# A change to a kernel

A Trainium2 kernel in Tile. Each change is traced through the code before it is run; then its result is given, and at the end why.

## The inputs

From the reference program:

~~~python
D_MODEL = 1024
BATCH = 1
SEQ = 256
DEPTH = 2
GRID_W = 64
CTX_LEN = 256
HEAD_DIM = 64
N_BRANCH = 4
BRANCH_W = 256
MLA_HEADS = 4
MLA_NOPE = 64
MLA_ROPE = 32
MLA_V = 64
MLA_Q_RANK = 256
MLA_KV_RANK = 256
ML_HEADS = 4
ML_HEAD_DIM = 64
ML_CHUNK = 128
WG_HEADS = 4
WG_KV_HEADS = 2
WINDOW = 128
Q_BLOCK = 128
FN_GROUPS = 4
FN_GROUP_W = 64
D_FF = 2816
ROPE_BASE = 10000.0
EPS = 1e-6
IN_SPLITS = (MLA_Q_RANK, MLA_KV_RANK, MLA_ROPE,
             ML_HEADS * ML_HEAD_DIM, ML_HEADS * ML_HEAD_DIM, ML_HEADS * ML_HEAD_DIM, ML_HEADS * ML_HEAD_DIM, 4 * ML_HEADS,
             WG_HEADS * HEAD_DIM, WG_KV_HEADS * HEAD_DIM, WG_KV_HEADS * HEAD_DIM,
             FN_GROUPS * FN_GROUP_W)
D_IN = sum(IN_SPLITS)
kernel_name = "hybrid_dit_mla_mlstm_swa_fnet"
_drawn_inputs = setup_inputs
def setup_inputs(seed: int = 0) -> dict:
    key = jax.random.key(seed)
    ks = jax.random.split(key, 32)
    f32 = jnp.float32
    L, D = DEPTH, D_MODEL
    def nrm(k, shape, scale=1.0):
        return jax.random.normal(k, shape, f32) * scale
    def gain(k, shape):
        return 1.0 + nrm(k, shape, 0.05)
    f_bias = jnp.linspace(3.0, 6.0, ML_HEADS, dtype=f32)
    b_ml_gates = jnp.concatenate([
        nrm(ks[14], (L, ML_HEADS), 0.1),
        f_bias + nrm(ks[15], (L, ML_HEADS), 0.1),
        nrm(ks[16], (L, ML_HEADS), 0.1),
        f_bias + nrm(ks[17], (L, ML_HEADS), 0.1)], axis=-1)
    return {
        "x": nrm(ks[0], (BATCH, SEQ, D)),
        "c": nrm(ks[1], (BATCH, D)),
        "ctx": nrm(ks[2], (BATCH, CTX_LEN, D)),
        "c_ctx": nrm(ks[3], (D,)),
        "w_mod": nrm(ks[4], (L, D, 6 * D), 0.5 * D ** -0.5),
        "b_mod": nrm(ks[5], (L, 6 * D), 0.02),
        "g_pre_mix": gain(ks[6], (L, D)),
        "g_post_mix": gain(ks[7], (L, D)),
        "g_pre_ffn": gain(ks[8], (L, D)),
        "g_post_ffn": gain(ks[9], (L, D)),
        "w_in": nrm(ks[10], (L, D, D_IN), D ** -0.5),
        "g_qa": gain(ks[11], (L, MLA_Q_RANK)),
        "w_uq": nrm(ks[12], (L, MLA_Q_RANK, MLA_HEADS * (MLA_NOPE + MLA_ROPE)), MLA_Q_RANK ** -0.5),
        "g_kva": gain(ks[13], (L, MLA_KV_RANK)),
        "w_ukv": nrm(ks[18], (L, MLA_KV_RANK, MLA_HEADS * (MLA_NOPE + MLA_V)), MLA_KV_RANK ** -0.5),
        "w_ml_conv": nrm(ks[19], (L, 3, 2 * ML_HEADS * ML_HEAD_DIM), 3 ** -0.5),
        "b_ml_gates": b_ml_gates,
        "wg_sink": nrm(ks[20], (L, WG_HEADS), 0.5),
        "w_gate": nrm(ks[21], (L, N_BRANCH, D, D), D ** -0.5),
        "b_gate": nrm(ks[22], (L, N_BRANCH, D), 0.02),
        "w_branch": nrm(ks[23], (L, N_BRANCH, BRANCH_W, D), BRANCH_W ** -0.5),
        "w_out": nrm(ks[24], (L, D, D), D ** -0.5),
        "w_up": nrm(ks[25], (L, D, 2 * D_FF), D ** -0.5),
        "w_ffn_conv": nrm(ks[26], (L, 3, D_FF), 3 ** -0.5),
        "b_ffn_conv": nrm(ks[27], (L, D_FF), 0.02),
        "w_down": nrm(ks[28], (L, D_FF, D), D_FF ** -0.5),
    }
def setup_inputs(seed=0):
    import zlib
    import numpy as np
    out = dict(_drawn_inputs(seed))
    spreads = {}
    factors = {'g_post_ffn': 2.732,
     'g_qa': 8.0,
     'g_kva': 8.0,
     'wg_sink': 8.0,
     'b_gate': 8.0,
     'b_ffn_conv': 7.67}
    for name, (base, spread) in spreads.items():
        noise = np.random.default_rng([zlib.crc32(name.encode()), seed]).standard_normal(out[name].shape)
        drawn = base * np.exp(spread * noise) if base else spread * noise
        out[name] = jnp.asarray(drawn.astype(out[name].dtype))
    for name, factor in factors.items():
        out[name] = (out[name] * factor).astype(out[name].dtype)
    return out
~~~

## The kernel

This version passes the check below. Parts that the changes do not touch are left out, as marked.

~~~python
from contextlib import ExitStack, nullcontext
import numpy as np
import concourse.bass as bass
import concourse.tile as tile
from concourse import mybir
from concourse._compat import with_exitstack
F32 = mybir.dt.float32
F32R = mybir.dt.float32r
BF16 = mybir.dt.bfloat16
I32 = mybir.dt.int32
AF = mybir.ActivationFunctionType
ALU = mybir.AluOpType
AX = mybir.AxisListType
D = 1024
KT = D // 128
SEQ = 256
CTX = 256
T = CTX + SEQ
NT = T // 128
L = 2
D_FF = 2816
NF = D_FF // 128
GRID_W = 64
EPS = 1e-6
BIG = 1e30
MLA_SCALE = 96.0 ** -0.5
WG_SCALE = 0.125
V_BMOD, V_GPRE, V_GPOST, V_GPREF, V_GPOSTF = 0, 48, 56, 64, 72
V_GQA, V_GKVA, V_MLCONV, V_BGATE = 80, 82, 84, 96
V_FCONV, V_FB, V_MLB, V_SINK, V_N = 128, 194, 216, 232, 236
C_ID, C_ONE, C_DFT, C_CC, C_CS = 0, 128, 256, 768, 896
C_WCOS, C_WSIN, C_MCOS, C_MSIN = 1024, 1280, 1536, 1792
C_TU, C_TL, C_K = 2048, 2176, 2304
C_MASK, C_N = 2304, 2816
WMAX = 1024
FG = (8, 7, 7)
NA, NB = 432, 256
KA, KB = 2, 4
AHEAD = 2
# ... lines 40 to 55 left out
    def tables(nf):
        inv = (np.float32(10000.0) ** (-np.arange(nf, dtype=np.float32) / np.float32(nf))).astype(np.float32)
        cos, sin = [], []
        for pos in (row, col):
            a = (inv[:, None] * pos[None, :]).astype(np.float32)
            cos += [np.cos(a.astype(np.float64))] * 2
            sin += [-np.sin(a.astype(np.float64)), np.sin(a.astype(np.float64))]
        return np.concatenate(cos), np.concatenate(sin)
# ... lines 64 to 77 left out
def fm(a):
    return np.swapaxes(a.reshape(a.shape[:-1] + (-1, 128)), -1, -2)
def tiles_fm(w):
    l, k, m = w.shape
    return w.reshape(l, k // 128, 128, m // 128, 128).transpose(0, 3, 2, 1, 4).reshape(l, m // 128, 128, -1)
def pack(x, c, ctx, c_ctx, w_mod, b_mod, g_pre_mix, g_post_mix, g_pre_ffn, g_post_ffn,
         w_in, g_qa, w_uq, g_kva, w_ukv, w_ml_conv, b_ml_gates, wg_sink,
         w_gate, b_gate, w_branch, w_out, w_up, w_ffn_conv, b_ffn_conv, w_down):
    A = {}
# ... lines 87 to 109 left out
        A[n] = t.reshape(L, KT, 128, -1).transpose(0, 2, 1, 3).reshape(L, 128, -1)
# ... lines 111 to 123 left out
    up = tiles_fm(w_up).reshape(L, 2, NF, 128, 1024)
# ... lines 125 to 127 left out
class Net:
    def __init__(self, ctx, tc, A, dbg=None):
        self.tc, self.nc, self.A, self.dbg = tc, tc.nc, A, dbg
        pool = lambda n, **k: ctx.enter_context(tc.tile_pool(name=n, **k))
        self.cp = pool("cp", bufs=1)
        self.wp = pool("wp", bufs=3)
        self.up = pool("up", bufs=16)
        self.hp = pool("hp", bufs=16)
        self.tp = pool("tp", bufs=6)
        self.sp = pool("sp", bufs=3)
        self.dp = pool("dp", bufs=2, space=bass.MemoryType.DRAM)
        self.ps = pool("ps", bufs=4, space=bass.MemoryType.PSUM)
        self.n = 0
    def nm(self, s):
        self.n += 1
        return f"{s}_{self.n}"
    def u(self, shape, dt=F32):
        return self.up.tile([128] + list(shape), dt, tag="u", name=self.nm("u"))
    def t2(self, shape, dt=F32, tag="t2", bufs=None):
        tag = {"kwg": "kr", "P": "pp", "PT": "pp", "ytm": "pp", "dg": "pp", "yt": "pp", "cv": "pp"}.get(tag, tag)
        bufs = {"t2": 8, "rs": 2, "kr": 2, "pp": 5, "tg": 2}[tag]
        return self.tp.tile([128] + list(shape), dt, tag=tag, name=self.nm(tag), bufs=bufs)
    def sm(self, shape, tag, dt=F32, bufs=3):
        return self.sp.tile([128] + list(shape), dt, tag=tag, name=self.nm(tag), bufs=bufs)
    def pg(self, shape):
        return self.ps.tile([128] + list(shape), F32, tag="g", name=self.nm("pg"), bufs=3)
    def pa(self, shape):
        return self.ps.tile([128] + list(shape), F32, tag="a", name=self.nm("pa"), bufs=5)
    def pf(self, shape):
        self.turn = not getattr(self, "turn", False)
        return self.pa(shape) if self.turn else self.pg(shape)
    def weights(self, src, cols, ahead=False):
        nc = self.nc
        st = self.wp.tile([128, WMAX], F32, tag="st", name=self.nm("st"))
        if ahead:
            hi, lo = self.u([WMAX], F32R), self.u([WMAX], F32R)
        else:
            hi = self.wp.tile([128, WMAX], F32R, tag="wh", name=self.nm("wh"))
            lo = self.wp.tile([128, WMAX], F32R, tag="wl", name=self.nm("wl"))
        nc.sync.dma_start(out=st[:, :cols], in_=src)
        held = self.held > 0
        self.held -= 1
        with self.tc.issue_after(self.act) if held else nullcontext():
            nc.scalar.copy(hi[:, :cols], st[:, :cols])
        with self.tc.issue_after(self.res) if held else nullcontext():
            (nc.gpsimd if ahead or held else nc.vector).tensor_tensor(lo[:, :cols], st[:, :cols], hi.bitcast(F32)[:, :cols], op=ALU.subtract)
        return hi, lo
    def mm3_steps(self, out, pairs, n=None):
        mm = self.nc.tensor.matmul
        n = n or len(pairs)
        for i, (ah, al, bh, bl) in enumerate(pairs):
            mm(out, ah, bh, start=i == 0, stop=False)
            mm(out, ah, bl, start=False, stop=False)
            mm(out, al, bh, start=False, stop=i == n - 1)
            yield 3 * bh.shape[-1]
    def mm3(self, out, pairs):
        for _ in self.mm3_steps(out, pairs):
            pass
    def gemm_steps(self, out, w, x, cols, k0=0, m=128, ms=128, off=0):
        wh, wl = w
        pairs = []
        for k, (xh, xl) in enumerate(x):
            s = slice(off + (k0 + k) * ms, off + (k0 + k) * ms + m)
            pairs.append((wh[:, s], wl[:, s], xh[:, cols], xl[:, cols]))
        return self.mm3_steps(out, pairs)
    def gemm(self, *args, **kw):
        for _ in self.gemm_steps(*args, **kw):
            pass
    def fill(self, us):
        self.owed = min(self.owed, 0) + us * 2400
        while self.owed > 0 and self.fillers:
            try:
                self.owed -= next(self.fillers[0])
            except StopIteration:
                self.fillers.pop(0)
    def finish(self, f):
        while f in self.fillers:
            self.fill(1)
        self.owed = 0
    def gemm_tm(self, outs, x, ws, n, kg):
        steps = []
        for tt, out in outs:
            cols = slice(tt * 128, tt * 128 + 128)
            pairs = []
            for k, (xh, xl) in enumerate(x):
                s = slice((k % kg) * n, (k % kg) * n + n)
                pairs.append((k // kg, s, xh[:, cols], xl[:, cols]))
            steps.append(self.mm3_steps(out, ((xh, xl, ws[i][0][:, s], ws[i][1][:, s]) for i, s, xh, xl in pairs), len(pairs)))
        return zip(*steps, strict=True)
    def split(self, hi, lo, src, scale=None):
        nc = self.nc
        if scale is None:
            nc.scalar.copy(hi, src)
            nc.vector.tensor_tensor(lo, src, hi.bitcast(F32), op=ALU.subtract)
        else:
            nc.scalar.activation(hi, src, AF.Copy, scale=scale)
            nc.vector.scalar_tensor_tensor(lo, src, scale, hi.bitcast(F32), op0=ALU.mult, op1=ALU.subtract)
    def stack_q(self, dst, src, cols):
        nc = self.nc
        for i in range(2):
            own, oth = slice(64 * i, 64 * i + 64), slice(64 - 64 * i, 128 - 64 * i)
            nc.scalar.copy(dst[own, i, cols], src[own, cols])
            nc.vector.tensor_tensor(dst[oth, i, cols], src[own, cols], dst.bitcast(F32)[own, i, cols], op=ALU.subtract)
    def stack_k(self, hi, lo, src, cols):
        nc = self.nc
        for i in range(2):
            own, oth = slice(64 * i, 64 * i + 64), slice(64 - 64 * i, 128 - 64 * i)
            nc.scalar.copy(hi[own, i, cols], src[own, cols])
            nc.scalar.copy(hi[oth, i, cols], src[own, cols])
            nc.vector.tensor_tensor(lo[own, cols], src[own, cols], hi.bitcast(F32)[own, i, cols], op=ALU.subtract)
# ... lines 238 to 254 left out
    def spread(self, r):
        n = r.shape[-1]
        ps = self.pa([T])
        for j in range(n):
            self.nc.tensor.transpose(ps[:, j * 128:j * 128 + 128], r[:, j:j + 1].to_broadcast([128, 128]), self.ident)
        return ps[:, :n * 128]
    def sums(self, out, parts, n):
        prev = None
        for j in range(n):
            for i, p in enumerate(parts):
                ins = self.nc.tensor.matmul(out[:, j:j + 1], p[:, j * 128:j * 128 + 128], self.one[:, 0:1], start=i == 0, stop=i == len(parts) - 1)
                if i == 0:
                    self.chain(ins, prev)
            prev = (ins.ins if hasattr(ins, "ins") else ins).name
    def squares(self, tiles, cols):
        nc = self.nc
        w = cols.stop - cols.start
        part = []
        for i in range(0, len(tiles), 2):
            a, b = self.t2([w]), self.t2([w])
            nc.scalar.activation(a, tiles[i][:, cols], AF.Square)
            nc.scalar.activation(b, tiles[i + 1][:, cols], AF.Square)
            nc.vector.tensor_tensor(a, a, b, op=ALU.add)
            part.append(a)
        return part
    def rstd(self, tiles, cols, room):
        n = (cols.stop - cols.start) // 128
        part = self.squares(tiles, cols)
        room()
        ps = self.pa([NT])
        self.sums(ps, part, n)
        v = self.sm([16], "nv", bufs=1)[:, :n]
        self.nc.vector.tensor_scalar(v, ps[:, :n], 1.0 / (128 * len(tiles)), EPS, op0=ALU.mult, op1=ALU.add)
        return self.spread(self.rsqrt(v))
    def new_pair(self):
        return tuple(self.hp.tile([128, T], F32R, tag="h", name=self.nm(n)) for n in ("hh", "hl"))
    def new_h(self):
        return [self.new_pair() for _ in range(KT)]
    def modulate(self, h, m, c0, r, Am, Bm, vector=False):
        nc = self.nc
        oc = slice(c0, T)
        hi, lo = h[m]
        t = self.t2([T])
        nc.vector.tensor_tensor(t[:, oc], self.x[m][:, oc], r, op=ALU.mult)
        for cs, b in self.streams(c0):
            a, s = Am[:, m, b:b + 1], Bm[:, m, b:b + 1]
            nc.scalar.activation(hi[:, cs], t[:, cs], AF.Identity, scale=a, bias=s)
            if vector:
                nc.vector.tensor_scalar(t[:, cs], t[:, cs], a, s, op0=ALU.mult, op1=ALU.add)
            else:
                nc.scalar.activation(t[:, cs], t[:, cs], AF.Identity, scale=a, bias=s)
        nc.vector.tensor_tensor(lo[:, oc], t[:, oc], hi.bitcast(F32)[:, oc], op=ALU.subtract)
    def post_tile(self, src, m, c0, G, more):
        nc = self.nc
        oc = slice(c0, T)
        yg = self.acc[:, m, oc]
        new = [self.t2([T])[:, oc] for _ in range(3 if more else 1)]
        nc.scalar.activation(new[0], src[:, oc], AF.Square)
        for cs, b in self.streams(c0):
            act = nc.scalar.activation(self.acc[:, m, cs], src[:, cs], AF.Identity, scale=G[:, m, b:b + 1])
        if more:
            act = nc.scalar.activation(new[2], yg, AF.Square)
            nc.vector.tensor_tensor(new[1], self.x[m][:, oc], yg, op=ALU.mult)
        if m == 0:
            self.run3 = new
        elif m < KT - 1:
            for a, b in zip(self.run3, new):
                nc.vector.tensor_tensor(a, a, b, op=ALU.add)
        else:
            self.last3 = new
            self.act = getattr(act, "ins", act)
            self.held = 3
    def post_sums(self, parts, first):
        for i, p in parts:
            o = self.s12[32 * i - 32:32 * i] if i else self.s0
            self.nc.tensor.matmul(o[:, :p.shape[-1]], self.one[:, :o.shape[0]], p, start=first, stop=not first)
    def post_runs(self):
        self.s0, self.s12 = self.pa([T]), self.pa([T])
        self.post_sums(enumerate(self.run3), True)
    def fold(self, ps, w):
        p = ps.shape[0]
        tr = self.t2([w])[:p]
        self.nc.vector.transpose(tr, ps[:, :w])
        return tr.rearrange("p (j r) -> p j r", r=32)[:, :, 0]
    def unfold(self, r):
        J = r.shape[-1]
        o = self.t2([T], tag="rs")[:, :32 * J]
        self.nc.vector.transpose(o.rearrange("p (j r) -> p j r", r=32), r.unsqueeze(2).to_broadcast([128, J, 32]))
        return o
    def post_end(self, c0, more):
        nc = self.nc
        w = T - c0
        J = w // 32
        small = lambda t: self.sm([16], t, bufs=1)[:, :J]
        v, p, q, r4 = small("nv"), small("np"), small("nq"), small("nr")
        v2 = self.xms[0:32, c0 // 32:]
        parts = list(enumerate(self.last3))
        self.fill(0.4)
        self.post_sums(parts[:1], False)
        self.post_sums(parts[1:], False)
        self.fill(4)
        with self.tc.manual_schedule(engines={mybir.EngineType.DVE}):
            nc.vector.tensor_scalar(v, self.fold(self.s0, w), 1.0 / D, EPS, op0=ALU.mult, op1=ALU.add)
            if not more:
                return self.unfold(self.rsqrt(v)), None
            s, rb = [], []
            r = self.rsqrt(v, lambda: s.append(self.fold(self.s12[0:64], w)))
            s = s[0]
            nc.vector.tensor_tensor(p[32:64], s[32:64], r[32:64], op=ALU.mult)
            nc.vector.scalar_tensor_tensor(q[0:32], s[0:32], 2.0, p[32:64], op0=ALU.mult, op1=ALU.add)
            nc.vector.tensor_tensor(q[0:32], q[0:32], r[0:32], op=ALU.mult)
            nc.vector.scalar_tensor_tensor(v2, q[0:32], 1.0 / D, v2, op0=ALU.mult, op1=ALU.add)
            r2 = self.rsqrt(v2, lambda: rb.append(self.unfold(r)))
            for i in range(4):
                nc.vector.tensor_copy(r4[32 * i:32 * i + 32], r2)
            rx = self.unfold(r4)
        return rb[0], rx
    def residual(self, m, c0, rb, eng=None):
        eng = eng or self.nc.vector
        oc = slice(c0, T)
        t = self.t2([T])
        eng.tensor_tensor(t[:, oc], self.acc[:, m, oc], rb, op=ALU.mult)
        ins = eng.tensor_tensor(self.x[m][:, oc], self.x[m][:, oc], t[:, oc], op=ALU.add)
        if m == 0:
            self.res = getattr(ins, "ins", ins)
    def streams(self, c0):
        return [(slice(s, s + 256), 1 if s == 0 else 0) for s in (0, 256) if s >= c0]
    def new_pair(self):
        return tuple(self.hp.tile([128, T], F32R, tag="h", name=self.nm(n)) for n in ("hh", "hl"))
    def new_h(self):
        return [self.new_pair() for _ in range(KT)]
    def load_x(self, c0, queue=None):
        nc = self.nc
        self.x = []
        for m in range(0, KT, 2):
            t = self.u([2, T])
            (queue or nc.gpsimd).dma_start(out=t[:, :, c0:], in_=self.xd[:, m:m + 2, c0:])
            self.x += [t[:, 0], t[:, 1]]
    def start(self):
        nc, A = self.nc, self.A
        self.k = self.cp.tile([128, C_K], F32, tag="k", name="k")
        self.vec = [self.cp.tile([128, V_N], F32, tag=f"vec{l}", name=f"vec{l}") for l in range(L)]
        cin = self.cp.tile([128, 16], F32, tag="cin", name="cin")
        self.xms = self.cp.tile([128, T // 32], F32, tag="xms", name="xms")
        self.cs = self.cp.tile([128, KT, 32], F32, tag="cs", name="cs")
        nc.sync.dma_start(out=cin, in_=A["c"])
        nc.sync.dma_start(out=self.vec[0], in_=A["vecs"][0])
        nc.sync.dma_start(out=self.k[:, :256], in_=A["consts"][:, :256])
        self.xd = A["x"]
        self.load_x(0, nc.sync)
        nc.vector.memset(self.cs, 0.0)
        nc.scalar.activation(self.cs[:, :, 0:2], cin.rearrange("p (k t) -> p k t", t=2), AF.Silu)
        self.one = self.k[:, C_ONE:C_ONE + 128]
        self.ident = self.k[:, C_ID:C_ID + 128]
    def start2(self):
        nc, A = self.nc, self.A
        nc.sync.dma_start(out=self.k[:, 256:], in_=A["consts"][:, 256:C_K])
        wm = self.t2([T])
        nc.sync.dma_start(out=wm, in_=A["consts"][:, C_MASK:C_MASK + 512])
        for l in range(1, L):
            nc.sync.dma_start(out=self.vec[l], in_=A["vecs"][l])
        self.sel = self.cp.tile([128, 8], F32R, tag="sel", name="sel")
        nc.gpsimd.memset(self.sel.bitcast(F32), 0.0)
        for i in range(3):
            nc.vector.tensor_copy(self.sel[32 * i:32 * i + 8], self.ident[0:8, 0:8])
        self.idb = self.cp.tile([128, 128], BF16, tag="idb", name="idb")
        self.masks = self.cp.tile([128, 4, 128], BF16, tag="masks", name="masks")
        nc.vector.tensor_copy(self.idb, self.ident)
        nc.vector.tensor_copy(self.masks, wm.rearrange("p (a b) -> p a b", a=4))
    def kc(self, o, n, p=slice(0, 128)):
        return self.k[p, o:o + n]
    def mod_rounds(self, l, rounds, first, rest, pre):
        nc = self.nc
        if rounds[0] == 0:
            self.mods[l] = self.cp.tile([128, 48, 2], F32, tag=f"mod{l}", name=f"mod{l}")
        mods = self.mods[l]
        steps = [(r, k) for r in rounds for k in range(KT)]
        loaded = []
        def load(r, k, queue):
            st = self.u([4, 256])
            queue.dma_start(out=st, in_=self.A["wmod"][l, r, k].rearrange("p (g n) -> p g n", g=4))
            loaded.append(st)
        for rk in steps[:pre]:
            load(*rk, first)
        yield 0
        b = self.vec[l][:, V_BMOD:V_BMOD + 48].unsqueeze(2).to_broadcast([128, 48, 2])
        for i, (r, k) in enumerate(steps):
            if i + pre < len(steps):
                load(*steps[i + pre], rest)
            if k == 0:
                ps = self.pa([256])
            st = loaded.pop(0)
            for g in range(4):
                nc.tensor.matmul(ps[32 * g:32 * g + 32], self.cs[:, k], st[:, g], start=k == 0, stop=k == KT - 1)
            if k == KT - 1:
                tr = self.t2([256], tag="kr")
                nc.vector.transpose(tr, ps)
                src = tr.rearrange("p (t c) -> p t c", c=32)[:, :, 0:2]
                if r < 2:
                    src = src.rearrange("p (s m) t -> p s m t", s=2)
                    for s in range(2):
                        o = slice(8 * s + 4 * r, 8 * s + 4 * r + 4)
                        nc.vector.tensor_tensor(mods[:, o], src[:, s], b[:, o], op=ALU.add)
                else:
                    o = slice(8 * r, 8 * r + 8)
                    nc.vector.tensor_tensor(mods[:, o], src, b[:, o], op=ALU.add)
            yield 1200
    def gain(self, l, seg, vcol, plus_one, name, ms=(0, KT), o=None):
        nc = self.nc
        if o is None:
            o = self.cp.tile([128, KT, 2], F32, tag=f"{name}{l}", name=f"{name}{l}")
        n = ms[1] - ms[0]
        g = self.vec[l][:, vcol + ms[0]:vcol + ms[1]].unsqueeze(2).to_broadcast([128, n, 2])
        src = self.mods[l][:, seg * 8 + ms[0]:seg * 8 + ms[1]]
        dst = o[:, ms[0]:ms[1]]
        if plus_one:
            nc.vector.scalar_tensor_tensor(dst, src, 1.0, g, op0=ALU.add, op1=ALU.mult)
        else:
            nc.vector.tensor_tensor(dst, src, g, op=ALU.mult)
        return o
    def shift(self, l, seg):
        return self.mods[l][:, seg * 8:seg * 8 + 8]
    def rope(self, dst, src, cos, sin, perm):
        nc = self.nc
        n = dst.shape[0]
        b = dst.base_partition() if hasattr(dst, "base_partition") else None
        w = dst.shape[-1]
        full = self.t2([w])
        t = full[self.rows]
        nc.vector.stream_shuffle(t, src, perm)
        nc.vector.tensor_tensor(t, t, sin, op=ALU.mult)
        nc.vector.tensor_tensor(dst, src, cos, op=ALU.mult)
        nc.vector.tensor_tensor(dst, dst, t, op=ALU.add)
    def win(self, l, t, h, cols):
        w = self.weights(self.A["win"][l, t], 1024)
        ps = self.pg([T])
        self.gemm(ps[:, cols], w, h, cols)
        return ps
    def win_steps(self, l, t, h, cols):
        w = self.weights(self.A["win"][l, t], 1024)
        ps = self.pg([T])
        yield from self.gemm_steps(ps[:, cols], w, h, cols)
        return ps
    def tm_weights(self, l, i, ahead=False):
        name, n, kg, i = ("wta", NA, KA, i) if i < 4 else ("wtb", NB, KB, i - 4)
        return self.weights(self.A[name][l][:, kg * i * n:kg * (i + 1) * n], kg * n, ahead)
    def tm_start(self, h):
        self.tm = [self.pf([T]) for _ in range(NT)]
        self.tm_steps = self.gemm_tm([(tt, ps[:, :NA]) for tt, ps in enumerate(self.tm)], h, self.wtm, NA, KA)
    def token_major(self, l, h, c0):
        nc = self.nc
        self.vml = self.u([NT, 4, 65])
        self.vwg = self.cp.tile([128, NT, 2, 65], F32, tag="vwg", name=self.nm("vwg"))
        self.gt = self.cp.tile([128, NT, 16], F32, tag="gt", name=self.nm("gt"))
# ... lines 509 to 513 left out
        for _ in self.tm_steps:
            pass
        for tt, ps in enumerate(self.tm):
# ... lines 517 to 526 left out
    def newy(self):
        return self.u([2, T], F32R), self.u([2, T], F32R)
# ... lines 529 to 533 left out
        for si, (cs, _) in enumerate(self.streams(c0)):
# ... lines 535 to 556 left out
    def chain(self, ins, prev):
        if prev is not None:
            self.tc.add_manual_dep(ins.ins if hasattr(ins, "ins") else ins, prev, mybir.DependencyInfo(
                mybir.DependencyClass.NoSync, mybir.DependencyReason.DATA), reason="one accumulation at a time in a bank")
    def pv(self, O, j, lhs, rhs, prev):
        n = len(lhs)
        for i in range(n):
            ins = self.nc.tensor.matmul(O[:, j], lhs[i], rhs[i], start=i == 0, stop=i == n - 1)
            if i == 0:
                self.chain(ins, prev)
        return (ins.ins if hasattr(ins, "ins") else ins).name
    def to_fm(self, ytm, tt, y, mul=None):
        nc = self.nc
        yh, yl = y
        cs = slice(tt * 128, tt * 128 + 128)
        ps = self.pa([2, 128])
        for f in range(2):
            nc.tensor.transpose(ps[:, f], ytm[:, f * 128:f * 128 + 128], self.ident)
        if mul is not None:
            t = self.t2([2, 128])
            nc.vector.tensor_tensor(t, ps, mul[:, :, cs], op=ALU.mult)
            ps = t
        self.split(yh[:, :, cs], yl[:, :, cs], ps)
    def attend(self, tts, score, v_of, scale, y, room, sinks=None, masks=None):
        nc = self.nc
        tiles = {}
        def scores(tt, h):
            n = T if tt >= 2 else CTX
            S = self.pa([T])
# ... lines 586 to 598 left out
            P = self.t2([T], tag="P")
# ... lines 600 to 605 left out
        def turn(tt, h, S, P):
            n = T if tt >= 2 else CTX
            for j in range(n // 128):
                nc.tensor.transpose(S[:, j * 128:j * 128 + 128], P[:, j * 128:j * 128 + 128], self.ident)
            PT = self.t2([T], tag="PT")
            if h % 2:
                nc.scalar.copy(PT[:, :n], S[:, :n])
            else:
                nc.vector.tensor_copy(PT[:, :n], S[:, :n])
            return PT
# ... lines 616 to 637 left out
        for it in items + [None] * 3:
# ... lines 639 to 649 left out
            a = new
    def normed(self, l, src, cols, g, r):
        hi, lo = self.newy()
        for i in range(2):
            self.nc.vector.scalar_tensor_tensor(src[:, i, cols], src[:, i, cols], self.vec[l][:, g + i:g + i + 1], r, op0=ALU.mult, op1=ALU.mult)
            self.split(hi[:, i, cols], lo[:, i, cols], src[:, i, cols])
        return [(hi[:, i], lo[:, i]) for i in range(2)]
    def mla(self, l, h, c0):
        nc = self.nc
        allc = slice(0, T)
        oc = slice(c0, T)
        vec = self.vec[l]
# ... lines 662 to 665 left out
        def queries():
            for i in range(2):
                ps = self.win(l, i, h, oc)
                nc.scalar.copy(cq[:, i, oc], ps[:, oc])
# ... lines 670 to 680 left out
        kr = self.t2([T], tag="kr")[0:96]
# ... lines 682 to 685 left out
        K = [self.u([2, T]) for _ in range(2)]
        V = self.u([NT, 4, 65])
# ... lines 688 to 704 left out
        Q = [self.u([2, T]) for _ in range(2)]
# ... lines 706 to 716 left out
        room = (1.5, 1.5) if c0 == 0 else (1.2, 1.2)
# ... lines 718 to 721 left out
    def window_qk(self, l, h, c0):
        nc = self.nc
        allc, oc = slice(0, T), slice(c0, T)
# ... lines 725 to 727 left out
        def roped(ps, c0):
            t = self.t2([T])
            if c0 == 0:
                nc.scalar.copy(t[:, :CTX], ps[:, :CTX])
            self.rope(t[:, CTX:], ps[:, CTX:], cos, sin, perm)
            return t
        KH, KL = self.u([2, T], F32R), self.t2([T], F32R, tag="kwg")
        ps = yield from self.win_steps(l, 12, h, allc)
        self.stack_k(KH, KL, roped(ps, 0), allc)
        Q = [self.u([2, T], F32R) for _ in range(2)]
# ... lines 738 to 741 left out
    def window(self, l, h, c0):
        nc = self.nc
        Q, KH, KL = self.wqk
# ... lines 745 to 749 left out
        room = (1.5, 1.5) if c0 == 0 else (1.2, 1.2)
# ... lines 751 to 754 left out
    def conv3(self, dst, ps, segs, w, bias=None):
        nc = self.nc
        kw = {} if bias is None else {"bias": bias}
        cs = slice(segs[0].start, segs[-1].stop)
        n = len(segs)
        nc.scalar.activation(dst[:, cs], ps[:, cs], AF.Identity, scale=w[1], **kw)
        d = dst[:, cs].rearrange("p (s t) -> p s t", s=n)
        p = ps[:, cs].rearrange("p (s t) -> p s t", s=n)
        nc.vector.scalar_tensor_tensor(d[:, :, 1:], p[:, :, :255], w[0], d[:, :, 1:], op0=ALU.mult, op1=ALU.add)
        nc.vector.scalar_tensor_tensor(d[:, :, :255], p[:, :, 1:], w[2], d[:, :, :255], op0=ALU.mult, op1=ALU.add)
    def mlstm_gates(self, l):
        nc = self.nc
        sm = lambda tag: self.cp.tile([128, NT, 8], F32, tag=tag, name=self.nm(tag))
# ... lines 768 to 779 left out
        steps = [
            (pc[:, 0], tu, lf[:, :, 0:4]),
            (pc[:, 0, 1:4], one, bc(0, 0, 3)),
            (pc[:, 0, 2:4], one, bc(1, 0, 2)),
            (pc[:, 0, 3:4], one, bc(2, 0, 1)),
            (pc[:, 1], tl, lf[:, :, 4:8]),
# ... lines 786 to 806 left out
        MM = self.u([2, T])
        M = [MM[0:8, d] for d in range(2)]
# ... lines 809 to 820 left out
        P = self.u([2, T], F32R)
# ... lines 822 to 829 left out
        E = sm("gE")
        nc.scalar.activation(E, m, AF.Exp, scale=-1.0)
        return b, P, E
    def mlstm_qk(self, l, h, c0):
# ... lines 834 to 836 left out
        Q, KH, KL = [], [], None
        segs_q = [cs for cs, _ in self.streams(c0)]
        segs_k = [cs for cs, _ in self.streams(0)]
        for i in range(4):
# ... lines 841 to 848 left out
            if i == 2:
                KL = self.u([2, T], F32R)
# ... lines 851 to 858 left out
    def mlstm_og(self, l, h, c0):
        nc = self.nc
        oc = slice(c0, T)
        og = self.og = self.u([2, T])
        for i in range(2):
            ps = yield from self.win_steps(l, 8 + i, h, oc)
            nc.scalar.activation(og[:, i, oc], ps[:, oc], AF.Tanh, scale=0.5)
            nc.vector.tensor_scalar(og[:, i, oc], og[:, i, oc], 0.5, 0.5, op0=ALU.mult, op1=ALU.add)
    def mlstm(self, l, h, c0):
        nc = self.nc
        allc, oc = slice(0, T), slice(c0, T)
# ... lines 870 to 874 left out
        def wcols(W, d, j, a, c):
            o = 256 * (j // 2)
            return W[d][j // 2][:, j % 2, a * 128 - o:c * 128 - o]
        def decays(hd):
            W = [[self.u([2, T])] for _ in range(2)]
# ... lines 880 to 925 left out
        def values(hd, W):
            parts = []
            for d in range(2):
                O = self.pa([NT, 65])
# ... lines 930 to 950 left out
        Q, KH, KL = self.mlqk
        room = (4.0, 0.5, 2.0) if ctx_out else (2.0, 0.5, 1.0)
        self.fill(3)
        W = decays(0)
        for hd in range(4):
# ... lines 956 to 959 left out
            if hd < 3:
                W = decays(hd + 1)
# ... lines 962 to 968 left out
        return y
    def merge(self, l, s, h, y, c0, first):
        nc = self.nc
        oc = slice(c0, T)
# ... lines 973 to 990 left out
    def mixer(self, l, h, c0):
        nc = self.nc
        oc = slice(c0, T)
        self.acc = self.cp.tile([128, KT, T], F32, tag="acc", name=self.nm("acc"))
        self.hb = self.sm([32], "hb")
        nc.vector.tensor_scalar(self.hb, self.vec[l][:, V_BGATE:V_BGATE + 32], 0.5, None, op0=ALU.mult)
        self.token_major(l, h, c0)
        yf, ya = self.mla(l, h, c0)
        self.fillers += [self.mlstm_og(l, h, c0), self.merge(l, 0, h, ya, c0, False)]
        ym = self.mlstm(l, h, c0)
        self.fillers.append(self.merge(l, 1, h, ym, c0, False))
        yw = self.window(l, h, c0)
        self.fillers.append(self.merge(l, 2, h, yw, c0, False))
        self.finish(self.fillers[-1])
        if self.dbg:
            for n, y in (("yf", yf), ("ya", ya), ("ym", ym), ("yw", yw)):
                for i, p in enumerate("hl"):
                    self.dbg(f"{n}{p}{l}", y[i].bitcast(F32)[:, :, oc])
        al = []
        for m in range(KT):
            a = self.new_pair()
            self.split(a[0][:, oc], a[1][:, oc], self.acc[:, m, oc], scale=0.5)
            al.append(a)
        return al
    def project(self, l, al, c0, G):
        oc = slice(c0, T)
        self.ahead = [[None, None] for _ in range(AHEAD)]
        for m in range(KT):
            w = self.weights(self.A["wout"][l, m], 1024)
            i = KT - 2 - 2 * AHEAD
            if i <= m < KT - 2:
                self.ahead[(m - i) // 2][(m - i) % 2] = self.weights(self.A["wup"][l, (m - i) // 2, (m - i) % 2], 1024, True)
            ps = self.pf([T])
            for k, _ in enumerate(self.gemm_steps(ps[:, oc], w, al, oc)):
                if m == KT - 1 and k == KT - 2:
                    self.post_runs()
            self.post_tile(ps, m, c0, G, True)
    def ffn_up(self, l, h, j, g, segs):
        nc = self.nc
        vec = self.vec[l]
        oc = slice(segs[0].start, segs[-1].stop)
        if j == 0:
            self.first = [[self.pf([T]) for _ in w] for w in self.ahead]
            steps = [self.gemm_steps(p[:, oc], w, h, oc) for ps, ws in zip(self.first, self.ahead) for p, w in zip(ps, ws)]
            for _ in zip(*steps, strict=True):
                self.fill(0.5)
# ... lines 1037 to 1051 left out
    def ffn(self, l, h, c0, more):
        nc = self.nc
        oc = slice(c0, T)
        segs = [cs for cs, _ in self.streams(c0)]
        self.acc = self.cp.tile([128, KT, T], F32, tag="acc", name=self.nm("acc"))
        j0 = 0
        for n in FG:
            g = []
            for j in range(j0, j0 + n):
                g.append(self.u([2, T], F32R))
                self.ffn_up(l, h, j, g[-1], segs)
                if j == AHEAD - 1 and self.fillers:
                    self.finish(self.fillers[-1])
            if j0 == 0:
                G = self.gain(l, 5, V_GPOSTF, False, "G2")
            if j0 + n == NF:
                self.load_x(c0)
            for m in range(KT):
                ps = self.pf([T])
                w = self.weights(self.A["wdn"][l, m][:, 128 * j0:128 * (j0 + n)], 128 * n)
                for k, _ in enumerate(self.gemm_steps(ps[:, oc], w, [(t[:, 0], t[:, 1]) for t in g], oc)):
                    if j0 + n == NF and m == KT - 1 and k == n - 2:
                        self.post_runs()
                y = self.acc[:, m]
                if j0 == 0:
                    nc.scalar.copy(y[:, oc], ps[:, oc])
                else:
                    nc.vector.tensor_tensor(y[:, oc], y[:, oc], ps[:, oc], op=ALU.add)
                if j0 + n == NF:
                    self.post_tile(y, m, c0, G, more)
            j0 += n
    def between(self, n=1):
        for _ in range(n):
            while self.queue:
                try:
                    next(self.queue[0])
                    break
                except StopIteration:
                    self.queue.pop(0)
    def run(self):
        nc = self.nc
        self.start()
        self.queue, self.fillers, self.owed, self.held, self.mods = [], [], 0, 0, {}
        part = self.squares(self.x, slice(0, T))
        ps = self.pa([T])
        for i, p in enumerate(part):
            nc.tensor.matmul(ps, self.one, p, start=i == 0, stop=i == len(part) - 1)
        nc.vector.tensor_scalar(self.xms, self.fold(ps, T), 1.0 / D, EPS, op0=ALU.mult, op1=ALU.add)
        rb = self.unfold(self.rsqrt(self.xms))
        h = self.new_h()
        A = None
        self.wtm = []
        mod = self.mod_rounds(0, (0, 1), nc.sync, nc.sync, 8)
        next(mod)
        for r in range(2):
            for k in range(KT):
                next(mod)
                if r == 1 and 3 < k:
                    next(self.tm_steps)
            ms = (4 * r, 4 * r + 4)
            A, B = self.gain(0, 1, V_GPRE, True, "A1", ms, A), self.shift(0, 0)
            self.wtm += [self.tm_weights(0, i, i >= 3) for i in ((0, 1), (2, 3, 4))[r]]
            for m in range(*ms):
                self.modulate(h, m, 0, rb, A, B, True)
            if r == 0:
                self.tm_start(h)
        self.start2()
        self.queue = [self.mod_rounds(0, (2, 3, 4, 5), nc.gpsimd, nc.gpsimd, 1)]
        for l in range(L):
            last = l == L - 1
            c0 = CTX if last else 0
            if self.dbg:
                for k in range(KT):
                    self.dbg(f"hh{l}_{k}", h[k][0].bitcast(F32))
            al = self.mixer(l, h, c0)
            while self.queue:
                self.between()
            self.fillers = [self.mod_rounds(1, (4, 5) if last else (0, 1), nc.gpsimd, nc.sync, 8)]
            G = self.gain(l, 2, V_GPOST, False, "G1")
            self.load_x(c0)
            next(self.fillers[0])
            self.project(l, al, c0, G)
            h = self.new_h()
            rb, rx = self.post_end(c0, True)
            if last:
                self.fill(0.49 * KT)
            A, B = self.gain(l, 4, V_GPREF, True, "A2"), self.shift(l, 3)
            self.xd = self.dp.tile([128, KT, T], F32, tag="xd", name=self.nm("xd"))
            for m in range(KT):
                self.residual(m, c0, rb, nc.gpsimd if m == 0 else None)
                nc.gpsimd.dma_start(out=self.xd[:, m, c0:], in_=self.x[m][:, c0:])
                self.modulate(h, m, c0, rx, A, B)
            self.ffn(l, h, c0, not last)
            if not last:
                self.wtm = [self.tm_weights(l + 1, i, True) for i in range(2)]
                self.fillers = [self.mod_rounds(1, (2, 3), nc.gpsimd, nc.sync, 8)]
            rb, rx = self.post_end(c0, not last)
            if not last:
                A, B = self.gain(l + 1, 1, V_GPRE, True, "A1"), self.shift(l + 1, 0)
                h = self.new_h()
            self.xd = self.dp.tile([128, KT, T], F32, tag="xd", name=self.nm("xd"))
            for m in range(KT):
                self.residual(m, c0, rb, nc.gpsimd if m == 0 and not last else None)
                if last:
                    nc.sync.dma_start(out=self.A["out"][m], in_=self.x[m][:, CTX:])
                else:
                    nc.gpsimd.dma_start(out=self.xd[:, m, CTX:], in_=self.x[m][:, CTX:])
                    self.modulate(h, m, c0, rx, A, B)
                    if m == 0:
                        self.wtm += [self.tm_weights(l + 1, i) for i in (2, 3, 4)]
            if not last:
                self.tm_start(h)
                for _ in range(KT):
                    next(self.tm_steps)
                    self.fill(0.5)
                self.finish(self.fillers[-1] if self.fillers else None)
@with_exitstack
def tile_net(ctx: ExitStack, tc: tile.TileContext, A, dbg=None):
    with tc.manual_schedule(engines={mybir.EngineType.PE}):
        Net(ctx, tc, A, dbg).run()
def kernel(**inputs):
    import concourse.bacc as bacc
    from concourse.bass_utils import run_bass_kernel_spmd
    arrays = pack(**{k: np.asarray(v) for k, v in inputs.items()})
    nc = bacc.Bacc("TRN2", target_bir_lowering=False, num_devices=1)
    A = {k: nc.dram_tensor(k, v.shape, mybir.dt.from_np(v.dtype), kind="ExternalInput").ap() for k, v in arrays.items()}
    A["out"] = nc.dram_tensor("out", (KT, 128, SEQ), F32, kind="ExternalOutput").ap()
    with tile.TileContext(nc) as tc:
        tile_net(tc, A)
    r = run_bass_kernel_spmd(nc, [arrays], core_ids=[0])
    out = r.results[0]["out"]
    return np.ascontiguousarray(out.reshape(D, SEQ).T[None])
~~~

## The check

Each version is built for the chip and then run in the instruction-level simulator with its race detector on. The run must end, and the outputs must be finite and agree with the reference within bounds. A version can fail by a data race, a semaphore race, a deadlock, NaN or inf, wrong values, a read of memory that it has not written, or a refusal by the build. The simulator fills memory that was never written with NaN and refuses most reads of bytes that still belong to an earlier tile. Tile gives a tile its slot at its first write; tiles of one tag take their slots in the order in which the code first writes them, while other ready work may be reordered; a deadlock over slots is found when the kernel is built. The race detector takes semaphore waits and drains, with what follows from them, as order. Queue order serves between TensorE's matmuls and transposes, except in the row-tile case below; on another engine it does not order a compute instruction's write after an earlier compute instruction's read, whatever the distance. It also counts as data races, when nothing orders them, two engines on one PSUM bank and 32-partition quadrant, reads included; two matmuls from different row tiles of one tiling mode into one bank and quadrant; and two Pool instructions in which different Q7 cores both read or both write the same 16 partitions, the cores being counted from each operand's start partition. A wait on an engine's compute instruction covers its earlier compute instructions. Most reads of SBUF or PSUM bytes last written under another tensor's name are refused, padding included.

## Change 1, to the kernel above

~~~diff
--- before.py
+++ after.py
@@ -423,42 +423,44 @@
         nc.vector.tensor_copy(self.masks, wm.rearrange("p (a b) -> p a b", a=4))
     def kc(self, o, n, p=slice(0, 128)):
         return self.k[p, o:o + n]
-    def mod_rounds(self, l, rounds, first, rest, pre):
+    def mod_rounds(self, l, rounds):
         nc = self.nc
         if rounds[0] == 0:
             self.mods[l] = self.cp.tile([128, 48, 2], F32, tag=f"mod{l}", name=f"mod{l}")
         mods = self.mods[l]
-        steps = [(r, k) for r in rounds for k in range(KT)]
+        todo = [(r, k) for r in rounds for k in range(KT)]
         loaded = []
-        def load(r, k, queue):
-            st = self.u([4, 256])
-            queue.dma_start(out=st, in_=self.A["wmod"][l, r, k].rearrange("p (g n) -> p g n", g=4))
-            loaded.append(st)
-        for rk in steps[:pre]:
-            load(*rk, first)
-        yield 0
-        b = self.vec[l][:, V_BMOD:V_BMOD + 48].unsqueeze(2).to_broadcast([128, 48, 2])
-        for i, (r, k) in enumerate(steps):
-            if i + pre < len(steps):
-                load(*steps[i + pre], rest)
-            if k == 0:
-                ps = self.pa([256])
-            st = loaded.pop(0)
-            for g in range(4):
-                nc.tensor.matmul(ps[32 * g:32 * g + 32], self.cs[:, k], st[:, g], start=k == 0, stop=k == KT - 1)
-            if k == KT - 1:
-                tr = self.t2([256], tag="kr")
-                nc.vector.transpose(tr, ps)
-                src = tr.rearrange("p (t c) -> p t c", c=32)[:, :, 0:2]
-                if r < 2:
-                    src = src.rearrange("p (s m) t -> p s m t", s=2)
-                    for s in range(2):
-                        o = slice(8 * s + 4 * r, 8 * s + 4 * r + 4)
-                        nc.vector.tensor_tensor(mods[:, o], src[:, s], b[:, o], op=ALU.add)
-                else:
-                    o = slice(8 * r, 8 * r + 8)
-                    nc.vector.tensor_tensor(mods[:, o], src, b[:, o], op=ALU.add)
-            yield 1200
+        def load():
+            if todo:
+                r, k = todo.pop(0)
+                st = self.u([4, 256])
+                nc.sync.dma_start(out=st, in_=self.A["wmod"][l, r, k].rearrange("p (g n) -> p g n", g=4))
+                loaded.append((r, k, st))
+        def steps():
+            b = self.vec[l][:, V_BMOD:V_BMOD + 48].unsqueeze(2).to_broadcast([128, 48, 2])
+            while loaded or todo:
+                if not loaded:
+                    load()
+                r, k, st = loaded.pop(0)
+                if k == 0:
+                    ps = self.pa([256])
+                for g in range(4):
+                    nc.tensor.matmul(ps[32 * g:32 * g + 32], self.cs[:, k], st[:, g], start=k == 0, stop=k == KT - 1)
+                if k == KT - 1:
+                    tr = self.t2([256], tag="kr")
+                    nc.vector.transpose(tr, ps)
+                    src = tr.rearrange("p (t c) -> p t c", c=32)[:, :, 0:2]
+                    if r < 2:
+                        src = src.rearrange("p (s m) t -> p s m t", s=2)
+                        for s in range(2):
+                            o = slice(8 * s + 4 * r, 8 * s + 4 * r + 4)
+                            nc.vector.tensor_tensor(mods[:, o], src[:, s], b[:, o], op=ALU.add)
+                    else:
+                        o = slice(8 * r, 8 * r + 8)
+                        nc.vector.tensor_tensor(mods[:, o], src, b[:, o], op=ALU.add)
+                load()
+                yield 1200
+        return steps(), load
     def gain(self, l, seg, vcol, plus_one, name, ms=(0, KT), o=None):
         nc = self.nc
         if o is None:
@@ -1012,11 +1014,12 @@
             self.split(a[0][:, oc], a[1][:, oc], self.acc[:, m, oc], scale=0.5)
             al.append(a)
         return al
-    def project(self, l, al, c0, G):
+    def project(self, l, al, c0, G, load):
         oc = slice(c0, T)
         self.ahead = [[None, None] for _ in range(AHEAD)]
         for m in range(KT):
             w = self.weights(self.A["wout"][l, m], 1024)
+            load()
             i = KT - 2 - 2 * AHEAD
             if i <= m < KT - 2:
                 self.ahead[(m - i) // 2][(m - i) % 2] = self.weights(self.A["wup"][l, (m - i) // 2, (m - i) % 2], 1024, True)
@@ -1101,8 +1104,9 @@
         h = self.new_h()
         A = None
         self.wtm = []
-        mod = self.mod_rounds(0, (0, 1), nc.sync, nc.sync, 8)
-        next(mod)
+        mod, load = self.mod_rounds(0, (0, 1))
+        for _ in range(8):
+            load()
         for r in range(2):
             for k in range(KT):
                 next(mod)
@@ -1116,7 +1120,8 @@
             if r == 0:
                 self.tm_start(h)
         self.start2()
-        self.queue = [self.mod_rounds(0, (2, 3, 4, 5), nc.gpsimd, nc.gpsimd, 1)]
+        mod, load = self.mod_rounds(0, (2, 3, 4, 5))
+        self.queue = [mod]
         for l in range(L):
             last = l == L - 1
             c0 = CTX if last else 0
@@ -1126,11 +1131,11 @@
             al = self.mixer(l, h, c0)
             while self.queue:
                 self.between()
-            self.fillers = [self.mod_rounds(1, (4, 5) if last else (0, 1), nc.gpsimd, nc.sync, 8)]
+            mod, load = self.mod_rounds(1, (4, 5) if last else (0, 1))
+            self.fillers = [mod]
             G = self.gain(l, 2, V_GPOST, False, "G1")
             self.load_x(c0)
-            next(self.fillers[0])
-            self.project(l, al, c0, G)
+            self.project(l, al, c0, G, load)
             h = self.new_h()
             rb, rx = self.post_end(c0, True)
             if last:
@@ -1144,7 +1149,9 @@
             self.ffn(l, h, c0, not last)
             if not last:
                 self.wtm = [self.tm_weights(l + 1, i, True) for i in range(2)]
-                self.fillers = [self.mod_rounds(1, (2, 3), nc.gpsimd, nc.sync, 8)]
+                mod, load = self.mod_rounds(1, (2, 3))
+                self.fillers = [mod]
+                load()
             rb, rx = self.post_end(c0, not last)
             if not last:
                 A, B = self.gain(l + 1, 1, V_GPRE, True, "A1"), self.shift(l + 1, 0)
@@ -1167,7 +1174,7 @@
                 self.finish(self.fillers[-1] if self.fillers else None)
 @with_exitstack
 def tile_net(ctx: ExitStack, tc: tile.TileContext, A, dbg=None):
-    with tc.manual_schedule(engines={mybir.EngineType.PE}):
+    with tc.manual_schedule(engines={mybir.EngineType.PE, mybir.EngineType.SP}):
         Net(ctx, tc, A, dbg).run()
 def kernel(**inputs):
     import concourse.bacc as bacc
~~~

### Trace

1. The diff, hunk by hunk.
 - `mod_rounds`: now takes `(l, rounds)` and returns `(steps(), load)`. Each `load()` takes one tag `u` tile `[4, 256]` and fills it through `nc.sync`. The generator no longer prefetches; it calls `load()` after each step's matmuls.
 - `project`: gains a `load` argument, called once per `m` after `weights(wout)`.
 - `run`, start: `mod, load = ...` with eight `load()` calls instead of `next(mod)`.
 - `run`, after `start2`: the queue holds the new generator, with nothing preloaded.
 - `run`, before `project`: the eight up-front gpsimd loads go; `load` is passed on.
 - `run`, after `ffn`: a new generator and a single `load()`.
 - `tile_net`: `manual_schedule` covers PE and SP, so every `nc.sync` DMA keeps the order of the code.

2. Data and operands of the new `mod_rounds`. `loaded.append((r, k, st))` and `loaded.pop(0)` stay in step with `todo.pop(0)`, so tile (r, k) meets `self.cs[:, k]`. `ps` is set at k == 0 and survives the yields. For rounds (0, 1), 16 tiles are used; at the last one `todo` is empty and `load()` does nothing, so the loop ends. The first `next(mod)` now runs a real step; the old `yield 0` and its matching `next` calls are both gone. The closure names `b`, `mods` and `ps` are all bound before use. A DMA from DRAM into SBUF through SP is legal, and all 4 KiB per partition are written before a matmul reads them. The values are sound.

3. Startup slots in tag `u`, which has 16 buffers. `load_x(0, nc.sync)` takes 4 and the eight loads make 12. Trip k = 0: the matmuls on L0 come first, then `load()` takes a tile, so the count returns to 12. After r = 0 it is still 12, with L8 to L15 loaded. During r = 1 `todo` is empty, so the count falls to at most 4. `tm_weights(0, i, i >= 3)` for i = 3, 4 adds 4 tiles, making at most 8. In SP order the weights of i = 0, 1 stand behind loads whose slots come free through earlier PE steps. `tm_start(h)` builds lazily, and its steps start in r = 1 after those weights. Nothing here waits on a later SP instruction.

4. Layer 0, mixer. The generator for rounds 2 to 5 is stepped from `between()`, whose calls inside the mixer are left out. It holds one prefetched tile after each step. How that meets the peak use of `u` in `attend`, `decays` and others cannot be read from the printed lines. It is left open. After the mixer, `while self.queue: self.between()` drains the generator, so none of its tiles is live afterwards.

5. `project` in layer 0: which `u` tiles are taken, in order of first write? Before it, `self.load_x(c0)` takes x0 to x3 (four tiles `[2, T]`, 4 KiB each). They are read in `post_tile` and in `residual` after `post_end`, so they stay live throughout. In the loop, `i = KT - 2 - 2 * AHEAD` = 8 - 2 - 4 = 2, so the weights ahead come at m = 2, 3, 4, 5, each with `hi, lo = self.u([WMAX], F32R), self.u([WMAX], F32R)`.
 - m = 0: L0, total 5.
 - m = 1: L1, total 6.
 - m = 2: L2, hi, lo, total 9.
 - m = 3: L3, hi, lo, total 12.
 - m = 4: L4, hi, lo, total 15.
 - m = 5: L5, total 16. Then hi and lo would be 17 and 18.
 - m = 6: L6 would be 19.
 - m = 7: L7 would be 20.

6. A total of 20 against 16 disagrees with the passing code's `bufs=16`, where 4 + 8 + 8 = 20 holds as well. There the eight mod tiles came first, on gpsimd, making 12. The tiles ahead of m = 2 and 3 filled 16, and those of m = 4 and 5 waited. Only ScalarE copies and Pool subtractions were blocked. The two `st` tiles they read were held, which left one of the 3 `st` slots for the wout weights of m = 5, 6, 7. ScalarE is not under manual schedule, so other ready copies could pass. PE reached `post_end`, `self.fill(0.4)` ran the first mod step and slots began to return. What waited there was never in front of an instruction needed by `project`.

7. Is that still so with `load()` in the loop? The only readers of L0 to L7 are `nc.tensor.matmul(ps[32 * g:...], self.cs[:, k], st[:, g], ...)` in `steps()`. These are traced by `next(self.fillers[0])` in `fill`. `project` calls `weights`, `load`, `pf`, `gemm_steps`, `post_runs` and `post_tile`, and none of them calls `fill`. The first fill is `self.fill(0.4)` in `post_end`, traced after all of `project`. PE is in manual order, so L0's matmuls follow the gemm of m = 7.

8. Can the weights ahead release anything? Their readers are the `gemm_steps` of `ffn_up` at j == 0, later still. The x tiles go after `residual`, which needs `post_end`, itself after m = 7. So all 16 holders (x0 to x3, L0 to L5, and the pairs of m = 2, 3, 4) are released only after the gemm of m = 7.

9. What stands behind L6 on SP? The tail of SP in code order is: st(wout 5), L5, st(wup for m = 5), st(wout 6), L6, st(wout 7), L7. L6 needs a `u` slot at its first write, and the hi and lo of m = 5 are also ahead of it in the tag. SP may not pass L6, because `manual_schedule` now names `EngineType.SP`. So `nc.sync.dma_start(out=st[:, :cols], in_=src)` for wout 7 stays behind it.

10. The cycle: L6 waits for a slot; the earliest release is L0's matmul; in PE order that follows the gemm of m = 7; that gemm reads `wh` and `wl` made from st(wout 7); that DMA is behind L6 on SP. Could `st` slots or another schedule loosen it? The fixed edges are the SP order, the PE order and the slots of tag `u`; reordering on ScalarE, VectorE or Pool adds no seventeenth slot. Live tiles from omitted code could only make the block come sooner.

11. The rest, briefly. After `ffn`, the single `load()` and the later prefetches take one tile at a time. After startup, the DMAs of `load_x` and `xd` remain on gpsimd. PSUM use of `ps = self.pa([256])` is as before, and PE order still separates its matmuls. The DRAM tiles `xd` are tracked by Tile and not touched. No race stands out.

12. Weighing. The data path is right, and the startup closes by counting. The mixer is open, but could at most give an earlier fault of the same slot kind. The loop in `project` closes a cycle among SP order, PE order and the 16 slots of `u` at m = 6 of layer 0, on every schedule. The forecast is that slot allocation comes to a stop while the kernel is being built, reported as a deadlock.

Verdict before the run: it deadlocks (chance of passing: 5 in 100).

### Result

The version deadlocked.

~~~text
DeadlockException: Deadlock detected!
Tile u_913_4400 (needed by I-4403, InstTensorCopy from kernel.py::171) is waiting for a slot of tag 'u' of pool 'up' (bufs=16); all of that tag's slots are held by u_855_4148, u_856_4150, u_857_4152, u_858_4154, u_862_4162, u_870_4203, u_878_4247, u_880_4250, u_881_4251, u_889_4297, u_891_4300, u_892_4301, u_900_4347, u_902_4350, u_903_4351, u_911_4397.
If the tiles on a line above must be live at the same time, raise bufs= for their tag or give some of them another tag.
  line 1186, in kernel: with tile.TileContext(nc) as tc:
~~~

## Trying a fix

Steps 5 to 10 found it. `u_913` is `hi` for m = 5; `u_855` to `u_858` are x0 to x3, `u_862`, `u_870`, `u_878`, `u_889`, `u_900`, `u_911` are L0 to L5, the other six three pairs. Of 16 slots, project can spare four for `load()`.

~~~diff
--- before.py
+++ after.py
@@ -1020,5 +1020,6 @@
         for m in range(KT):
             w = self.weights(self.A["wout"][l, m], 1024)
-            load()
+            if m < KT // 2:
+                load()
             i = KT - 2 - 2 * AHEAD
             if i <= m < KT - 2:
~~~

Four x tiles, eight tiles ahead and four loads make exactly 16, so SP reaches the last wout weights. Afterwards each step frees a slot on PE before its own `load()` takes one, keeping at most four prefetched. The count has no spare slot, but the message lists no other live holder. Layer 1 has the same count. Behind the deadlock, left-out code or a race could still hide a fault; that weighs little. Chance of passing: 88 in 100.

The patched version passed the check.

The run confirms the count: with `load()` limited to m = 0 to 3, `project` takes no more `u` tiles than there are slots, and no second fault showed; the patched version was not run on a chip. The patch cures the fault for the check. It gives up the loads at m = 4 to 7, so four mod tiles are prefetched there, not eight. That `project` can spare only four is too strict: by the count of step 5, L5 still gets the sixteenth slot and the first `load()` without one is L6. Four loads keep all of `project` within the slots, but they are not shown to be the most that would build.

## Why change 1 failed

On a queue kept in code order, a load that waits for a slot must not stand in front of another load whose work must come before any release of that slot. The rule comes from the fixed orders: both PE and SP are under `manual_schedule`, and tag `u` has a fixed number of buffers.

Before the change, `project` asked for as many tiles, but SP was not held to code order and the mod preloads went through gpsimd. The `wout` loads on SP therefore never stood behind a blocked mod load.

On a chip. The build stops while the instructions are being ordered, so no program exists and nothing reaches a chip.

The trace in hindsight. Steps 5 and 7 to 10 decided it: the 16 holders, their last readers behind the m = 7 gemm, and L6 ahead of the m = 7 weights on SP.

Step 6 is false in one detail: "left one of the 3 `st` slots for the wout weights of m = 5, 6, 7". The `st` tile of the m = 5 `wout` precedes the `wup` one of m = 5, so two slots were open to it, and one only for m = 6 and 7. The conclusion does not depend on this. Step 1 is also wrong that the generator "no longer prefetches": it loads nothing up front, but its `load()` after each step still fetches a later step's tile, as step 4 counts.

Step 4 left the mixer open because it rested on left-out lines. The patched version was built and run through it, so its slots suffice.

To carry over. When prefetch loads stand on a queue kept in code order, count the tag's live tiles at each prefetch. If no slot can be released before work whose own loads stand behind that prefetch, the count up to and including it must not exceed `bufs`.
